# A change to a kernel

A Trainium2 kernel in raw Bass. Each change is traced through the code before it is run; then its result is given, and at the end why.

## The inputs

From the reference program:

~~~python
D_MODEL = 1024
BATCH = 1
SEQ = 512
DEPTH = 1
DEC_BATCH = 8
DEC_SEQ = 4
PAST_LEN = 2048
PAGE_SIZE = 128
D_MIX = D_MODEL
NSA_WIDTH = D_MIX // 2
GM_WIDTH = D_MIX - NSA_WIDTH
HEAD_DIM = 64
N_HEADS = NSA_WIDTH // HEAD_DIM
N_KV = 2
HPG = N_HEADS // N_KV
KV_WIDTH = N_KV * HEAD_DIM
L_BLK = 64
N_SEL = 16
WINDOW = 512
WIN_QBLK = 128
SEL_QBLK = 16
CMP_HIDDEN = 2 * HEAD_DIM
GM_DIM = 64
GM_GROUPS = GM_WIDTH // GM_DIM
CHUNK = 128
N_EGROUPS = 4
EXPERTS_PER_GROUP = 4
N_EXPERTS = N_EGROUPS * EXPERTS_PER_GROUP
TOP_K = 2
EXPERT_HIDDEN = 512
N_PROJ = NSA_WIDTH + 6 * KV_WIDTH + 3 * N_HEADS + 2 * GM_WIDTH
EPS = 1e-6
NEG_INF = -1e30
kernel_name = 'hymba_gmlp_nsa_hmoe_step'
~~~

The reference program's inputs, by name, type and shape:

~~~text
x_prompt: float32 [1, 512, 1024]
x_sample: float32 [8, 4, 1024]
cache_cmp_kv: float32 [1, 160, 128, 2, 2, 64]
cache_sel_kv: float32 [1, 160, 128, 2, 2, 64]
state_win_kv: float32 [1, 8, 512, 2, 2, 64]
page_table: int32 [8, 16]
norm1_g: float32 [1, 1024]
w_in: float32 [1, 1024, 2328]
pe_cmp: float32 [1, 2, 64, 64]
w_cmp1: float32 [1, 2, 4096, 128]
w_cmp2: float32 [1, 2, 128, 64]
gm_ln_g: float32 [1, 8, 64]
gm_ln_b: float32 [1, 8, 64]
w_spatial: float32 [1, 8, 128, 128]
b_spatial: float32 [1, 8, 128]
out_norm_g: float32 [1, 1024]
w_out: float32 [1, 1024, 1024]
norm2_g: float32 [1, 1024]
w_router_group: float32 [1, 1024, 4]
b_router_group: float32 [1, 4]
w_router_expert: float32 [1, 1024, 16]
b_router_expert: float32 [1, 16]
w_gate_e: float32 [1, 16, 1024, 512]
w_up_e: float32 [1, 16, 1024, 512]
w_down_e: float32 [1, 16, 512, 1024]
final_norm_g: float32 [1024]
~~~

## The kernel

This version passes the check below. Parts that the changes do not touch are left out, as marked.

~~~python
from contextlib import ExitStack
import numpy as np
import concourse.bass as bass
from concourse import mybir
F32 = mybir.dt.float32
I32 = mybir.dt.int32
U32 = mybir.dt.uint32
ALU = mybir.AluOpType
ACT = mybir.ActivationFunctionType
AX = mybir.AxisListType.X
P = 128
D = 1024
KD = D // P
SEQ = 512
NB, NT = 8, 4
NS = NB * NT
TOK = SEQ + NS
PT = SEQ // P
TILES = PT + 1
ROWS = [P] * PT + [NS]
# ... lines 21 to 26 left out
WIN = 512
NPOOL = 160
W = 512
GM = 8
CUT = [(0, 512), (512, 1024), (1024, 1304), (1816, 2328), (1304, 1816)]
BLK_Q, BLK_KC, BLK_KW, BLK_V, BLK_U = range(5)
WIN_SLOT = (4, 5, 4, 5, 5)
WIN_AT = (0, 0, 1024, 0, 0)
# ... lines 35 to 39 left out
E, EH = 16, 512
FE = EH // P
CAP = 128
MIDDLE_CAP = 96
LIGHT_CAP = 64
FIXED = 2
HEAVY = (E - FIXED) // 2
FULL_AT = (6, 8)
FULL = len(FULL_AT)
PASSES = 1 + -(-(TOK - LIGHT_CAP) // CAP)
EPS = 1e-6
def is_light(n):
    return FIXED <= n < E - 3 and n % 2 == 1 or n in (E - 2, E - 1)
def cap_of(n):
    if n < FIXED or n in FULL_AT or n >= E:
        return CAP
    return LIGHT_CAP if is_light(n) else MIDDLE_CAP
BIG = 1e30
FAR = 1 << 20
HALF = NB // 2
SLOT = 4096
# ... lines 61 to 68 stand in the diff
C_PB = C_GM + 2
C_PM = C_PB + PT * 64
# ... lines 71 to 86 stand in the diff
    c = np.zeros((P, C_ND), np.float32)
    p = np.arange(P)
    c[:, C_ID:C_ID + P] = np.eye(P)
    c[:, C_ONE:C_ONE + P] = 1
    c[:, C_TRI:C_TRI + P] = p[:, None] <= p[None, :]
    b, g, h, t = p // 32, p // 16 % 2, p // 4 % 4, p % 4
    same = (b[:, None] == b) & (g[:, None] == g) & (t[:, None] == t)
    c[:, C_HS:C_HS + P] = same
    head = g * HPG + h
    slope = slopes()[head]
    for hf in range(2):
        token = (hf * HALF + b) * NT + t
        for r in range(P):
            c[token[r], C_SG + hf * P + r] = 1
            c[r, C_SO + (hf * H + head[r]) * NS + token[r]] = 1
# ... lines 102 to 113 left out
    q = np.arange(NS)
    c[:NS, C_WS:C_WS + NS] = (q[:, None] // NT == q // NT) & (q[:, None] <= q)
    c[:, C_IE:C_IE + E] = np.arange(E)
    for hh in range(H):
        own = slice(64 * (hh // HPG), 64 * (hh // HPG) + 64)
        c[own, C_QF + hh % HPG] = slopes()[0] / slopes()[hh]
# ... lines 120 to 125 left out
    c[:, C_CU:C_CU + NS] = np.where(mine & (back >= 0), slope[:, None] * back, BIG)
    dist = now[:, None] - (PAST - WIN + np.arange(WIN))
    c[:, C_WB:C_WB + WIN] = np.where(dist <= WIN, slope[:, None] * dist, BIG)
    at = np.arange(FIXED, E)
    light = np.array([is_light(n) for n in at])
    full = np.array([cap_of(n) == CAP for n in at])
    middle = ~light & ~full
    c[:, C_SX:C_SX + E - FIXED] = np.select([full, middle], [np.cumsum(full) - 1, FULL + np.cumsum(middle) - 1],
# ... lines 134 to 140 left out
def hybrid_layer(nc, t, o):
    scratch_h2 = nc.dram_tensor("h2_rows", (TOK, D), F32, kind="Internal").ap()
    scratch_x3 = nc.dram_tensor("x3_rows", (TOK + CAP, D), F32, kind="Internal").ap()
    with ExitStack() as ctx:
# ... lines 145 to 147 left out
        def sem(name):
            if name not in sems:
                sems[name] = ctx.enter_context(nc.semaphore(name))
            return sems[name]
        ring = sb("ring", [P, 6, SLOT])
# ... lines 153 to 156 left out
        kvn = sb("kvn", [P, TILES, W])
        ugr = sb("ugr", [P, TILES * W])
        vnr = sb("vnr", [P, TILES * W])
        tabs = sb("tabs", [P, 4096])
        work = sb("work", [P, 3072])
        cst = sb("cst", [P, C_ND])
# ... lines 163 to 179 left out
        slot_row = kcs[:, 0:CAP]
        slot_row_i = kcs[:, P:P + CAP].bitcast(I32)
# ... lines 182 to 188 left out
        pb = [ps[:, i, :] for i in range(8)]
        ident = cst[:, C_ID:C_ID + P]
        ones = cst[:, C_ONE:C_ONE + P]
# ... lines 192 to 199 left out
        w1 = ring[:, 0:2, :].rearrange("p s (l h) -> p s l h", h=P)
        hc = work[:, 0:1024].rearrange("p (c n) -> p c n", c=2)
        xp = ring[:, 4, 0:1024].rearrange("p (i c l n) -> p c i l n", i=PT, c=2, l=32)
# ... lines 203 to 206 left out
        lng = tabs[:, 0:512]
        lnb = tabs[:, 512:1024]
        wst = tabs[:, 1024:2048].rearrange("p (g n) -> p g n", g=GM)
        lsq = tabs[:, 2048:2560]
        wss = tabs[0:NS, 2560:2816].rearrange("p (g n) -> p g n", g=GM)
        bst = tabs[:, 2816:2824]
        bss = tabs[0:NS, 2824:2832]
        lst = tabs[:, 2832:2872]
# ... lines 215 to 222 left out
        prob = [tabs[:, 1024 * k:1024 * (k + 1)].rearrange("p (g n) -> p g n", g=G) for k in range(3)]
        pts = [xr[:, 3072 + 1024 * k:4096 + 1024 * k].rearrange("p (g n) -> p g n", g=G) for k in range(2)]
        xc = rt[:, 224:352]
        distance = tabs[:, 3072:3584]
        oT = [tabs[:, 3584:4096], xr[:, 2048:2560]]
# ... lines 228 to 231 left out
        g2 = tabs[:, 0:1024]
        h2 = [tabs[:, 1024 * (1 + k):1024 * (2 + k)] for k in range(2)]
        h2T = tabs[:, 3072:4096].rearrange("p (c n) -> p c n", c=KD)
# ... lines 235 to 242 left out
        kvf = kvn[:, :, :].rearrange("p i n -> p (i n)")
        ye = [kvf[:, 1024 * k:1024 * (k + 1)] for k in range(2)]
# ... lines 245 to 249 left out
        h_light = qf[:, 1792:2048]
        hT_middle = qf[:, 0:384]
        sg_middle = qf[:, 1024:1408]
        h_middle = kwT[:, 0:384]
        slot_w_high = slots[:, 2 * PASSES * E:2 * PASSES * E + E]
# ... lines 255 to 261 stand in the diff
        picked = work[:, 768:768 + (E - FIXED) ** 2].rearrange("p (i e) -> p i e", e=E - FIXED)
        count_key = work[:, 1024:1024 + E - FIXED]
        rank = work[:, 1040:1040 + E - FIXED]
        caps = vcp[:, 0:E]
        excess = work[:, 1072:1072 + E]
        in_place = work[:, 1088:1088 + E - FIXED]
# ... lines 268 to 270 left out
        expert_at = ints[:, 32:32 + E - FIXED]
        SPREAD = ((0, 0), (0, 1), (1, 0), (1, 1), (4, 0), (4, 1), (2, 0), (2, 1), (3, 0), (3, 1))
        SUMMED = [[SPREAD.index((i, n)) + 1 for n in range(2)] for i in range(TILES)]
        SUM_BANK = (0, 2, 4, 6, 0)
        NORM_ORDER = (0, 1, 2, 4, 3)
        NORMED = [NORM_ORDER.index(i) for i in range(TILES)]
        gf = [buf[:, PT * W:TILES * W] for buf in (ugr, vnr)]
        y_last = tabs[:, 1024:2048]
        token_row = work[:, 0:TOK]
        rows_of_last = cst[:, C_SL:C_SL + TOK]
        down_slots = ([ring[:, 0, D * f:D * f + D] for f in range(FE)], [ring[:, 1, D * f:D * f + D] for f in range(FE)],
                      [work[:, D:2 * D], work[:, 2 * D:3 * D], xr[:, SLOT:SLOT + D], cst[:, C_HS:C_HS + D]])
# ... lines 283 to 294 left out
        def after(eng, name, value):
            if not isinstance(value, int) or value > 0:
                eng.wait_ge(sem(name), value)
        def is_split(n):
            return cap_of(n) < CAP
        def split_before(n):
            return sum(is_split(m) for m in range(n))
        def expert_units(b, first, eng, last, ahead=None):
            def unit(e, half, par):
                return e, b * E + e, par, b * (E // 2) + half
            def turn(*u):
                if ahead is not None:
                    ahead(*unit(*u))
            turn(0, 0, 0)
            first(*unit(0, 0, 0))
            turn(1, 0, 1)
            first(*unit(1, 0, 1))
            turn(2, 1, 0)
            last(*unit(0, 0, 0))
            first(*unit(2, 1, 0))
            turn(3, 1, 1)
            last(*unit(1, 0, 1))
            with eng.Fori(1, E // 2 - 1) as m:
                first(*unit(2 * m + 1, m, 1))
                turn(2 * m + 2, m + 1, 0)
                last(*unit(2 * m, m, 0))
                first(*unit(2 * m + 2, m + 1, 0))
                turn(2 * m + 3, m + 1, 1)
# ... lines 323 to 352 left out
        ORDER = (0, 1, 2, PT, 3)
        block = ctx.enter_context(nc.Block())
        @block.sync
        def _(sp):
            def load(dst, src, name):
                sp.dma_start(dst, src).then_inc(sem(name), 16)
# ... lines 359 to 365 left out
            wv = ring[:, WIN_SLOT[BLK_Q], 0:KD * (b - a)].rearrange("p (k n) -> p k n", k=KD)
# ... lines 367 to 379 left out
            load(lng, t["ln_g"].to_broadcast([P, 512]), "gm_in")
            load(lnb, t["ln_b"].to_broadcast([P, 512]), "gm_in")
            load(tabs[:, 1024:2048], t["ws_t"], "gm_in")
            load(tabs[0:NS, 2560:2816], t["ws_s"], "gm_in")
            load(bst, t["bs_t"], "gm_in")
            load(bss, t["bs_s"], "gm_in")
            load(distance, t["alibi"][:, 0:512], "alibi_in")
# ... lines 387 to 401 left out
            def state(hf):
                load(ring[:, STATE_SLOT[hf], :].rearrange("p (q n) -> p q n", q=HALF),
                     t["win"][hf * HALF:(hf + 1) * HALF].rearrange("q p n -> p q n"),
                     "ring_in%d" % STATE_SLOT[hf])
            def selected(hf, part=slice(0, 256), held=None):
                for q in range(0, HALF, 2):
                    load_pages(sp, held[q] if hf else page_numbers(sp, PAGES * q), t["sel_pages"], ring[:, SEL_SLOT[q], :],
                               "sel_in%d" % q, part)
            wo = ring[:, 4:6, :].rearrange("p s n -> p (s n)").rearrange("p (k n) -> p k n", k=KD)
            def w_out(half):
                k = KD // 2 * half
                load(wo[:, k:k + KD // 2, :], t["w_out"][k * P:k * P + KD // 2 * P, :].rearrange("(k p) n -> p k n", p=P),
                     "ring_in%d" % (4 + half))
            def x_rows(i, name):
                load(x2[0:ROWS[i], i, :], t["x"][i * P:i * P + ROWS[i], :], name)
# ... lines 417 to 436 left out
            load(wr, t["w_router"], "vectors_in")
            load(br, t["b_router"].to_broadcast([P, 20]), "vectors_in")
            load(g2, t["g2"].to_broadcast([P, D]), "vectors_in")
            NEAR = 5
            def slab(name, e):
                if isinstance(e, int):
                    return t[name][e]
                return t[name][bass.ds(e, 1), :, :].rearrange("o p n -> (o p) n")
            def gate(e, n, par, turn):
                after(sp, "g_mm", n)
                load(ring[:, WG[par], :], slab("w_gate", e), "wg_in%d" % par)
            def gate_in_turn(e, n):
                after(sp, "g_mm", n - 2)
                load(gate_slots[n % 3], slab("w_gate", e), "wg_in%d" % (n % 3))
            def up(e, n, par, turn):
# ... lines 452 to 458 stand in the diff
                up(e, n, par, turn)
            def down(e, n, par, turn):
                after(sp, "y_mm", 2 * n)
                load(ring[:, WD[par], :], slab("w_down", e), "wd_in%d" % par)
            gate_in_turn(0, 0)
# ... lines 464 to 475 stand in the diff
                return sp.value_load(expert_at[0:1, n - FIXED:n - FIXED + 1], min_val=0, max_val=E - 1)
            placed = {FIXED: expert_of(FIXED)}
            gate_in_turn(placed[2], 2)
            sp.wait_ge(sem("logit_mm"), TILES)
            for k in range(2):
                sp.wait_ge(sem("h2_out%d" % k), 16 * (3 - k))
# ... lines 482 to 487 stand in the diff
                    for f in range(FE):
                        load(down_slots[n % 3][f], slab("w_down", placed[n])[:, D * f:D * f + D], "wd_last%d" % f)
                    return
                if n % 3 < 2:
                    load(ring[:, n % 3, :], slab("w_down", placed[n]), "wd_in%d" % (n % 3))
# ... lines 493 to 505 stand in the diff
                    down_in_turn(n - 1)
            down_in_turn(E - 1)
            sp.wait_ge(sem("flag_ready"), 1)
            more = sp.value_load(ints[0:1, 80:81], min_val=0, max_val=1)
            with sp.If(more != 0):
# ... lines 511 to 513 left out
            for i in range(TILES):
                if i == PT:
                    sp.wait_ge(sem("y_mm"), 2 * E - 2)
                load(x2[0:ROWS[i], i, :], scratch_x3[i * P:i * P + ROWS[i], :], "x3_in%d" % min(i, 3))
# ... lines 518 to 522 left out
            for n in range(2):
                sp.wait_ge(sem("out_ready"), TILES + n)
                sp.dma_start(o[0][i * P:(i + 1) * P, W * n:W * n + W], x2[:, i, W * n:W * n + W]).then_inc(sem("stored"), 16)
            sp.wait_ge(sem("stored"), 16 * (TILES + 1))
        @block.tensor
        def _(te):
            def mm(out, lhsT, rhs, start=True, stop=True):
                return nc.tensor.matmul(out, lhsT, rhs, start=start, stop=stop)
# ... lines 531 to 539 left out
            def compress(s):
# ... lines 541 to 551 left out
                raw = ring[:, 2:5, :].rearrange("p s n -> p (s n)")[:, 0:256 * count].rearrange(
# ... lines 553 to 568 left out
            turn = {BLK_Q: 4, BLK_KC: 3, BLK_KW: 1}
            def lanes(hf):
                return [(slice(32 * q, 32 * q + 32), hf * HALF + q) for q in range(HALF)]
            def project(n):
# ... lines 573 to 579 left out
                wv = ring[:, WIN_SLOT[nb], WIN_AT[nb]:WIN_AT[nb] + KD * (b - a)].rearrange("p (k n) -> p k n", k=KD)
# ... lines 581 to 636 left out
            def window_turned(hf):
# ... lines 638 to 642 left out
                nc.tensor.transpose(pb[SMALL][0:32, 0:128], pwin[:, WIN:WINW], ident).then_inc(sem("win_turned"), 1)
# ... lines 644 to 831 left out
            for g in range(GM):
                ins = mm(pb[6][0:NS, 64 * g:64 * g + 64], wss[:, g, :], vn[0:NS, PT, 64 * g:64 * g + 64])
# ... lines 834 to 838 left out
            def mix_turn(r):
                i = ORDER[r]
# ... lines 841 to 850 left out
                ins.then_inc(sem("mix_used"), 1)
            wo = ring[:, 4:6, :].rearrange("p s n -> p (s n)").rearrange("p (k n) -> p k n", k=KD)
            def out_product(r, n):
                i = ORDER[r]
                if n == 0:
# ... lines 856 to 858 left out
                    after(te, "x2_ready", 2 * r if r and ORDER[r - 1] == PT else 2 * r - 1)
                else:
                    after(te, "x2_ready", 2 * r)
                if i == PT:
                    for k in range(KD):
                        for q in range(4):
                            ins = mm(pb[4][NS * q:NS * q + NS, 0:256], mixT[r % 2][:, k, 0:NS],
# ... lines 866 to 869 left out
                for k in range(KD):
                    ins = mm(pb[4 + n][:, :], mixT[r % 2][:, k, :], wo[:, k, W * n:W * n + W], k == 0, k == KD - 1)
                ins.then_inc(sem("out_mm"), 1)
            def rows_in_columns(r, h):
                i = ORDER[r]
# ... lines 875 to 880 left out
                for k in range(4):
                    ins = nc.tensor.transpose(pb[2 + h][:, P * k:P * k + rows],
                                              x2[0:rows, i, W * h + P * k:W * h + P * k + P], ident[0:rows, 0:rows])
                ins.then_inc(sem("x2_turned"), 1)
            def router(r):
                rows = ROWS[ORDER[r]]
# ... lines 887 to 893 stand in the diff
                    ins = mm(pb[7][0:rows, 0:24], h2T[:, k, 0:rows], wrg[:, k, :], k == 0, k == KD - 1)
                ins.then_inc(sem("logit_mm"), 1)
            oh = rt[:, 188:268].rearrange("p (i e) -> p i e", e=E)
            run = rt[:, 268:284]
            def positions(r):
                te.wait_ge(sem("onehot_ready"), r + 1)
                after(te, "in_slot", r)
                if r:
                    mm(pb[6][:, E * r:E * r + E], ones, run, True, False)
                ins = mm(pb[6][:, E * r:E * r + E], cst[:, C_TRI:C_TRI + P], oh[:, r, :], r == 0, True)
# ... lines 904 to 907 left out
            def tokens_in_slots(r, first=0):
                te.wait_ge(sem("in_slot"), first + r + 1)
                rows = ROWS[ORDER[r]]
                for k in range(2):
                    ins = mm(pb[1][0:CAP, 0:E], in_slot[0:rows, r, k, 0:CAP],
# ... lines 913 to 915 left out
            def weights_in_slots():
                for r in range(TILES):
                    rows = ROWS[ORDER[r]]
                    for k in range(2):
                        ins = mm(pb[7][0:CAP, 128:128 + E], in_slot[0:rows, r, k, 0:CAP],
                                 slot_of[0:rows, r, k, 1, :], r == 0 and k == 0, r == PT and k == 1)
                ins.then_inc(sem("slot_mm"), 1)
            for v in range(LAST + 4):
                if 0 < v <= LAST:
                    scores(v)
                for piece in AFTER_SCORES.get(v, ()):
# ... lines 927 to 937 left out
                for piece in AFTER_ALL.get(v, ()):
# ... lines 939 to 942 left out
            for hh in range(H):
                for hf in range(2):
                    at = C_SO + (hf * H + hh) * NS
                    ins = mm(pb[3][0:NS, 64 * hh:64 * hh + 64], cst[:, at:at + NS], osm[:, hf, :], hf == 0, hf == 1)
            ins.then_inc(sem("osamp_mm"), 1)
# ... lines 948 to 985 left out
            weights_in_slots()
            def rows_turned(e, n, par, turn, cap=CAP):
                te.wait_ge(sem("xe_in%d" % par), 16 * (turn + 1))
                after(te, "xt_ready", 2 * n)
                for k in range(KD):
# ... lines 991 to 996 stand in the diff
                    after(te, "h_ready", n)
                else:
                    te.wait_ge(sem("hl_ready"), light_done)
# ... lines 1000 to 1020 stand in the diff
                te.wait_ge(sem("h_ready"), n + 1)
                if in_turn:
                    te.wait_ge(sem("wd_in%d" % (n % 3)), DOWN_LOADS[n % 3] * (n // 3 + 1))
                    wv = down_slots[n % 3]
                else:
                    te.wait_ge(sem("wd_in%d" % par), 16 * (turn - E // 2 + len(range(par, E - 1, 3)) + 1))
                    wv = down_slots[par]
                after(te, "y_out0", n - 1)
                after(te, "y_out1", n - 1)
                for c in range(2):
                    for f in range(FE):
                        ins = mm(pb[4 + 2 * par + c][0:cap, :], he[par][:, f, 0:cap], wv[f][:, W * c:W * c + W], f == 0, f == FE - 1)
                    ins.then_inc(sem("y_mm"), 1)
            def light_gate_up(n):
                te.wait_ge(sem("xt_ready"), 2 * n + 2)
                if is_split(n - 1):
                    te.wait_ge(sem("hl_ready"), split_before(n))
                else:
                    te.wait_ge(sem("h_ready"), n)
                for bank, done in ((2, "g_mm"), (3, "u_mm")):
                    if bank == 2:
# ... lines 1042 to 1048 stand in the diff
                        for q in range(2):
                            ins = mm(pb[bank][64 * q:64 * q + 64, 0:256], xeT[n % 2][:, k, 0:LIGHT_CAP],
                                     wv[:, k, 256 * q:256 * q + 256], k == 0, k == KD - 1)
                    ins.then_inc(sem(done), 1)
            def light_turned(n):
                te.wait_ge(sem("hl_ready"), split_before(n) + 1)
# ... lines 1055 to 1059 left out
            def light_down(n):
# ... lines 1061 to 1065 left out
                wv = down_slots[n % 3]
                for f in range(FE):
# ... lines 1068 to 1070 left out
                    for d in range(2):
                        ins = mm(pb[4 + 2 * (n % 2)][64 * d:64 * d + 64, :], hT_light[:, P * c + 64 * q:P * c + 64 * q + LIGHT_CAP],
                                 wv[f][:, W * d:W * d + W], f == 0, f == FE - 1)
# ... lines 1074 to 1076 left out
            def middle_gate_up(n):
                te.wait_ge(sem("xt_ready"), 2 * n + 2)
                if is_split(n - 1):
                    te.wait_ge(sem("hl_ready"), split_before(n))
                else:
                    te.wait_ge(sem("h_ready"), n)
                for bank, done in ((2, "g_mm"), (3, "u_mm")):
                    if bank == 2:
# ... lines 1085 to 1091 stand in the diff
                        for q in range(2):
                            mm(pb[bank][64 * q:64 * q + 64, 0:256], xeT[n % 2][:, k, 0:64],
                               wv[:, k, 256 * q:256 * q + 256], k == 0, k == KD - 1)
                    for k in range(KD):
                        for q in range(4):
                            ins = mm(pb[bank][32 * q:32 * q + REST, 256:384], xeT[n % 2][:, k, 64:MIDDLE_CAP],
                                     wv[:, k, 128 * q:128 * q + 128], k == 0, k == KD - 1)
# ... lines 1099 to 1106 left out
            def middle_down(n):
                te.wait_ge(sem("h_ready"), n + 1)
                te.wait_ge(sem("wd_in%d" % (n % 3)), DOWN_LOADS[n % 3] * (n // 3 + 1))
                wv = down_slots[n % 3]
                for f in range(FE):
                    q, c = divmod(f, 2)
                    for d in range(2):
                        ins = mm(pb[4 + 2 * (n % 2)][64 * d:64 * d + 64, :], hT_middle[:, P * c + 64 * q:P * c + 64 * q + 64],
                                 wv[f][:, W * d:W * d + W], f == 0, f == FE - 1)
                ins.then_inc(sem("y_mm"), 1)
                for f in range(FE):
                    for d in range(4):
                        ins = mm(pb[5 + 2 * (n % 2)][32 * d:32 * d + REST, 0:256], hT_middle[:, 256 + 32 * f:256 + 32 * f + REST],
                                 wv[f][:, 256 * d:256 * d + 256], f == 0, f == FE - 1)
# ... lines 1121 to 1123 left out
            def first_of(n):
                if is_light(n):
                    light_gate_up(n)
                elif is_split(n):
# ... lines 1128 to 1130 left out
            def last_of(n):
                if is_light(n):
                    light_down(n)
                elif is_split(n):
# ... lines 1135 to 1144 left out
            for n in range(2, E - 1):
# ... lines 1146 to 1150 left out
                elif is_split(n):
# ... lines 1152 to 1157 left out
            def last_expert_spread(i, n):
                j = SUMMED[i][n] - 1
                te.wait_ge(sem("last_rows"), 2)
                te.wait_ge(sem("y_out%d" % n), E)
                bank = pb[SUM_BANK[i] + n]
                if i == PT:
                    te.wait_ge(sem("x3_summed"), SUMMED[0][n])
                    for q in (2 * n, 2 * n + 1):
                        ins = mm(bank[NS * (q % 2):NS * (q % 2) + NS, 0:256], rows_of_last[:, SEQ:TOK],
# ... lines 1167 to 1193 left out
        def _(act):
# ... lines 1195 to 1383 left out
            def mix_square(i, junk):
                act.wait_ge(sem("mix_sq"), TILES + ORDER.index(i))
# ... lines 1386 to 1389 left out
            def mixed(r):
                rows = ROWS[ORDER[r]]
                act.wait_ge(sem("mix_used"), r + 1)
# ... lines 1393 to 1436 left out
            act.wait_ge(sem("osamp_mm"), 1)
            nc.scalar.copy(ov[0:NS, PT, :], pb[3][0:NS, :]).then_inc(sem("osamp_out"), 1)
# ... lines 1439 to 1463 left out
            def rows_out(n):
# ... lines 1465 to 1467 left out
                cap = cap_of(n)
                nc.scalar.copy(xeT[par][:, 0:4, 0:cap], pb[0][:, :].rearrange("p (k n) -> p k n", k=4)[:, :, 0:cap]
                               ).then_inc(sem("xt_ready"), 1)
            def silu(n):
# ... lines 1472 to 1474 left out
                cap = cap_of(n)
# ... lines 1476 to 1481 left out
                A(sg[par][:, :, 0:cap], pb[2][:, :].rearrange("p (f n) -> p f n", f=FE)[:, :, 0:cap], ACT.Silu).then_inc(sem("silu"), 1)
            def y_out(n):
# ... lines 1484 to 1486 left out
                cap = cap_of(n)
# ... lines 1488 to 1496 left out
                A(y_to(n)[:, 0:512], pb[4 + 2 * par][0:cap, :], ACT.Copy, scale=slot_w[0:cap, n:n + 1]).then_inc(sem("y_out0"), 1)
# ... lines 1498 to 1538 left out
        def _(dve):
# ... lines 1540 to 1555 left out
            dve.sem_inc(sem("rs_ready"), 1)
# ... lines 1557 to 1561 left out
            dve.sem_inc(sem("rs_ready"), 1)
            def position_bias():
# ... lines 1564 to 1572 left out
                dve.sem_inc(sem("pacc_ready"), 1)
            def turned(t):
# ... lines 1575 to 1594 left out
                if t == TILES - 1:
# ... lines 1596 to 1602 left out
                    dve.sem_inc(sem("qbd_ready"), 1)
# ... lines 1604 to 1613 left out
            dve.sem_inc(sem("gate_ready"), 1)
# ... lines 1615 to 1641 left out
            dve.sem_inc(sem("gm_ready"), 1)
# ... lines 1643 to 1649 left out
            def gating_samples():
# ... lines 1651 to 1657 left out
                dve.sem_inc(sem("gm_done"), 1)
# ... lines 1659 to 1668 left out
            def small_scores(hf):
# ... lines 1670 to 1676 left out
                ttr(pc, out[:, 0:32], cst[:, C_SB:C_SB + BLKS], mc).then_inc(sem("cmp_biased"), 1)
# ... lines 1678 to 1689 left out
            def importance(hf):
# ... lines 1691 to 1699 left out
                if hf == 1:
                    V.tensor_tensor(penalty, penalty, cst[:, C_BL:C_BL + BLKS], ALU.add).then_inc(sem("penalty_ready"), 1)
# ... lines 1702 to 1814 left out
            V.tensor_tensor(vcp[:, :].rearrange("p (h d) -> p h d", h=H),
                            small[:, 96:160][:, None, :].to_broadcast([P, H, HD]),
                            cst[:, C_VM:C_VM + H][:, :, None].to_broadcast([P, H, HD]), ALU.mult
# ... lines 1818 to 1831 left out
            def mix_mean(part):
                link(V.tensor_scalar(part, part, 1.0 / W, EPS, ALU.mult, ALU.add))
# ... lines 1834 to 1842 left out
            for v in range(LAST + 6):
# ... lines 1844 to 1856 left out
                for piece in AFTER_ALL.get(v, ()):
                    sampled(*piece)
            link(V.memset(small[:, 0:64], 1.0))
            dve.sem_inc(sem("attn_done"), 1)
# ... lines 1861 to 1879 left out
            nowhere = work[0:CAP, 2460:2460 + E]
            def routing_prepared():
                dve.wait_ge(sem("vectors_in"), 48)
                link(V.memset(work[:, 2240:2456], 0.0))
                link(V.memset(brg[:, 4:8], -BIG))
                for a, b, n in ((0, 0, 4), (4, 8, E)):
                    V.tensor_tensor(wrg[:, :, b:b + n], wr[:, :, a:a + n],
# ... lines 1887 to 1893 stand in the diff
                dve.wait_ge(sem("iota"), 2)
                V.tensor_copy(slot_row, slot_row_i)
                link(V.tensor_copy(token, ints[:, 20:25]))
                link(V.tensor_scalar(token, token, 1.0, None, ALU.add))
                link(V.tensor_scalar(empty_row, token[:, 0:1], float(TOK), None, ALU.add))
            def residual(r, n):
                i = ORDER[r]
                if n == 0 and r == 0:
                    dve.wait_ge(sem("x_in0"), 48)
                elif n == 0 and r == 2:
                    dve.wait_ge(sem("x_in1"), 64)
                dve.wait_ge(sem("out_mm"), 2 * r + n + 1)
                if i == PT:
                    for q in (2 * n, 2 * n + 1):
                        v = x2[0:NS, PT, 256 * q:256 * q + 256]
                        ins = V.tensor_tensor(v, pb[4][NS * q:NS * q + NS, 0:256], v, ALU.add)
                else:
                    v = x2[:, i, W * n:W * n + W]
                    ins = V.tensor_tensor(v, pb[4 + n][:, :], v, ALU.add)
                ins.then_inc(sem("x2_ready"), 1)
            def norm_of(r):
                i = ORDER[r]
# ... lines 1916 to 1920 left out
            def normed(r):
                i = ORDER[r]
# ... lines 1923 to 1928 left out
            def columns_out(r):
                rows = ROWS[ORDER[r]]
                dve.wait_ge(sem("x2_turned"), 2 * r + 2)
                after(dve, "logit_mm", r)
                V.tensor_copy(h2T[:, 4:8, 0:rows],
                              pb[3][:, :].rearrange("p (k n) -> p k n", k=4)[:, :, 0:rows]).then_inc(sem("x2T_ready"), 1)
            def chosen_of(r):
                i = ORDER[r]
# ... lines 1937 to 1945 left out
                link(V.tensor_tensor(le.rearrange("p (g e) -> p g e", g=4), lg[:, 8:24].rearrange("p (g e) -> p g e", g=4),
                                     mask4[:, :, None].to_broadcast([P, 4, 4]), ALU.add))
# ... lines 1948 to 1962 left out
            def placed(r):
                dve.wait_ge(sem("pos_mm"), r + 1)
                link(V.tensor_tensor(prod, chosen[:, r, :, :],
                                     pb[6][:, None, E * r:E * r + E].to_broadcast([P, 2, E]), ALU.mult))
# ... lines 1967 to 2012 left out
            dve.sem_inc(sem("rt_shifted"), 1)
            placed(4)
            def tokens_from(found, dst, step):
                cap, cols = found.shape
# ... lines 2017 to 2024 left out
            def weight_table(b):
                dve.wait_ge(sem("slot_mm"), 2 * b + 2)
                V.tensor_copy(slot_w[0:CAP, E * b:E * b + E], pb[7][0:CAP, 128:128 + E]).then_inc(sem("slots_ready"), 1)
# ... lines 2028 to 2060 left out
            def overflow_flag():
# ... lines 2062 to 2065 left out
                link(V.scalar_tensor_tensor(out=caps[:, FIXED:E], in0=caps[:, FIXED:E], scalar=float(LIGHT_CAP),
# ... lines 2067 to 2080 left out
            V.tensor_tensor(slot_of[:, :, :, 1, :], chosen, wk[:, :, :, None].to_broadcast([P, TILES, 2, E]), ALU.mult
                            ).then_inc(sem("weights_ready"), 1)
            experts_ranked()
            def rows_out(n):
                par = n % 2
                dve.wait_ge(sem("xt_mm"), n + 1)
                after(dve, "u_mm", n - 1)
                cap = cap_of(n)
                V.tensor_copy(xeT[par][:, 4:8, 0:cap], pb[1][:, :].rearrange("p (k n) -> p k n", k=4)[:, :, 0:cap]
                              ).then_inc(sem("xt_ready"), 1)
            def multiplied(n):
                par = n % 2
                dve.wait_ge(sem("u_mm"), n + 1)
                dve.wait_ge(sem("silu"), n + 1)
                cap = cap_of(n)
                if cap < CAP:
                    after(dve, "hl_turned", split_before(n if same_kind(n) else n - 1))
                    if cap == LIGHT_CAP:
# ... lines 2099 to 2103 left out
                after(dve, "y_mm", 2 * n - 2)
                V.tensor_tensor(he[par][:, :, 0:cap], sg[par][:, :, 0:cap], pb[3][:, :].rearrange("p (f n) -> p f n", f=FE)[:, :, 0:cap], ALU.mult
# ... lines 2106 to 2114 left out
            def y_out(n):
                dve.wait_ge(sem("y_mm"), 2 * n + 2)
                if n not in (E - 2, E - 1):
                    after(dve, "y_added", 16 * adds_to(n - 1))
                cap = cap_of(n)
                par = n % 2
                if cap == MIDDLE_CAP:
# ... lines 2122 to 2128 left out
                if cap == LIGHT_CAP:
# ... lines 2130 to 2132 left out
                V.tensor_scalar(y_to(n)[:, 512:1024], pb[5 + 2 * par][0:cap, :], slot_w[0:cap, n:n + 1], None, ALU.mult
                                ).then_inc(sem("y_out1"), 1)
            def last_expert_rows():
                dve.wait_ge(sem("iota"), 3)
                V.tensor_copy(token_row, token_row_i).then_inc(sem("last_rows"), 1)
                dve.wait_ge(sem("last_rows"), 1)
                V.tensor_copy(last_slot[0:LIGHT_CAP, :], slot_tokens[0:LIGHT_CAP, E - 1:E])
# ... lines 2140 to 2145 stand in the diff
                    placed_tables()
                    overflow_flag()
                    dve.wait_ge(sem("slots_ready"), 3)
                for n in range(E * b, E * b + E - 1):
                    rows_out(n + 1)
                    multiplied(n)
                    if n > E * b:
# ... lines 2153 to 2159 stand in the diff
                if b == 0:
                    split_columns(E - 1)
            experts(0)
            more = dve.value_load(ints[0:1, 80:81], min_val=0, max_val=1)
            y_out(E - 1)
            def summed(i, n):
# ... lines 2166 to 2170 left out
                if i == PT:
                    for q in (2 * n, 2 * n + 1):
                        v = x2[0:NS, PT, 256 * q:256 * q + 256]
                        ins = V.tensor_tensor(v, bank[NS * (q % 2):NS * (q % 2) + NS, 0:256], v, ALU.add)
                else:
                    v = x2[:, i, W * n:W * n + W]
                    ins = V.tensor_tensor(v, bank, v, ALU.add)
                ins.then_inc(sem("x3_summed"), 1)
            def last_norm(i):
# ... lines 2180 to 2183 left out
                if i in (2, 3):
                    for n in range(2):
                        ins = V.scalar_tensor_tensor(out=x2[:, i, W * n:W * n + W], in0=pb[SUM_BANK[i] + n], scalar=rs,
                                                     in1=gf[n], op0=ALU.mult, op1=ALU.mult)
                        if i == 3 or n == 1:
                            ins.then_inc(sem("out_ready"), 1)
                else:
                    for n in range(2):
                        v = x2[0:rows, i, W * n:W * n + W]
                        ins = V.scalar_tensor_tensor(out=v, in0=v, scalar=rs, in1=gf[n][0:rows, :],
                                                     op0=ALU.mult, op1=ALU.mult)
                    ins.then_inc(sem("out_ready"), 1)
            def sums_and_norms():
                dve.wait_ge(sem("vectors_in"), 80)
# ... lines 2198 to 2214 left out
            with dve.Else():
                V.tensor_tensor(over_shift, chosen, caps[:, None, None, :].to_broadcast([P, TILES, 2, E]), ALU.mult
# ... lines 2217 to 2220 left out
                for b in range(1, PASSES):
                    if b == 1:
                        ins = V.tensor_tensor(rt[:, 440:450], rt[:, 440:450], over_by, ALU.subtract)
                    else:
                        ins = V.tensor_scalar(rt[:, 440:450], rt[:, 440:450], -float(CAP), None, ALU.add)
# ... lines 2226 to 2237 left out
        def _(po):
# ... lines 2239 to 2269 left out
            po.dma_start(o[8], vn[0:NS, PT, :]).then_inc(sem("kv_out"), 16)
# ... lines 2271 to 2283 left out
            nc.gpsimd.iota(slot_row_i, pattern=[[1, CAP]], base=1, channel_multiplier=0).then_inc(sem("iota"), 1)
# ... lines 2285 to 2299 left out
            po.wait_ge(sem("mix_used"), TILES)
# ... lines 2301 to 2303 left out
            po.dma_start(scratch_x3[TOK:TOK + CAP, :], xe[0][0:CAP, :]).then_inc(sem("x2_out"), 16)
# ... lines 2305 to 2310 left out
            def gathered(n):
# ... lines 2312 to 2314 left out
                cap = cap_of(n)
# ... lines 2316 to 2318 left out
            def added(n):
# ... lines 2320 to 2324 left out
                cap = cap_of(n)
                po.indirect_dma_start(scratch_x3, bass.IndirectOffsetOnAxis(slot_tokens[0:cap, n:n + 1].bitcast(U32), 0),
                                      ye[n % 2][0:cap, :], None, compute_op=ALU.add, bounds_check=last_token, oob_is_err=False).then_inc(sem("y_added"), 16)
# ... lines 2328 to 2342 left out
            with po.If(more == 0):
                po.wait_ge(sem("y_added"), 16 * (E - 2))
                po.sem_inc(sem("y_all"), 1)
            with po.Else():
# ... lines 2347 to 2350 left out
                po.sem_inc(sem("y_all"), 1)
# ... lines 2352 to 2406 left out
~~~

## The check

Each version is built for the chip and then run in the instruction-level simulator with its race detector on. The run must end, and the outputs must be finite and agree with the reference within bounds. A version can fail by a data race, a semaphore race, a deadlock, NaN or inf, wrong values, a read of memory that it has not written, or a refusal by the build. The simulator fills memory that was never written with NaN and refuses most reads of bytes that still belong to an earlier tile.

## Change 1, to the kernel above

~~~diff
--- before.py
+++ after.py
@@ -61,8 +61,10 @@
 CURW = NS
 SELW = PAST + CURW
 WINW = WIN + CURW
-C_ID, C_ONE, C_TRI, C_HS = 0, 128, 256, 384
-C_SG = 512
+C_ID, C_ONE, C_TRI, C_IE = 0, 128, 256, 384
+C_SX = C_IE + E
+C_HS = C_SX + E - FIXED
+C_SG = C_HS + P
 C_SO = C_SG + 256
 C_HM = C_SO + 512
 C_GM = C_HM + 24
@@ -71,16 +73,14 @@
 C_SB = C_PM + PT * 64
 C_VM = C_SB + BLKS
 C_WS = C_VM + H
-C_IE = C_WS + NS
-C_QF = C_IE + E
+C_QF = C_WS + NS
 C_QI = C_QF + HPG
 C_SL = C_QI + HPG
 C_OF = C_SL + H
 C_BL = C_OF + L
 C_CU = C_BL + BLKS
 C_WB = C_CU + CURW
-C_SX = C_WB + WIN
-C_ND = C_SX + E - FIXED
+C_ND = C_WB + WIN
 def slopes():
     return np.exp2(-np.arange(1, H + 1, dtype=np.float64))
 def constants():
@@ -255,7 +255,15 @@
         slot_w_rest = slots[:, 2 * PASSES * E + E:2 * PASSES * E + 2 * E]
         WG, WU, WD = (2, 4), (3, 5), (0, 1)
         gate_slots = (ring[:, 2, :], ring[:, 4, :], xr[:, 0:SLOT])
-        up_slots = (ring[:, 3, :], ring[:, 5, :], tabs[:, :])
+        up_slots = (ring[:, 5, :], ring[:, 3, :], tabs[:, :])
+        up_spare = (kvf[:, 0:SLOT // 2], cst[:, C_HS:C_HS + SLOT // 2])
+        def up_weights(n):
+            if n == 1:
+                return [up_spare[k // 4][:, EH * (k % 4):EH * (k % 4) + EH] for k in range(KD)]
+            whole = up_slots[n % 3] if n else ring[:, WU[0], :]
+            return [whole[:, EH * k:EH * k + EH] for k in range(KD)]
+        def whole_weights(slot):
+            return [slot[:, EH * k:EH * k + EH] for k in range(KD)]
         found_rows = work[:, 0:E]
         heavier = work[:, 256:256 + (E - FIXED) ** 2].rearrange("p (e j) -> p e j", e=E - FIXED)
         placing = work[:, 512:512 + (E - FIXED) ** 2].rearrange("p (i e) -> p i e", e=E - FIXED)
@@ -452,7 +460,14 @@
                 after(sp, "u_mm", n)
                 load(ring[:, WU[par], :], slab("w_up", e), "wu_in%d" % par)
             def up_in_turn(e, n):
-                after(sp, "u_mm", n - 2)
+                if n == 0:
+                    load(ring[:, WU[0], :], slab("w_up", e), "wu_in1")
+                    return
+                if n == 1:
+                    load(up_spare[0], slab("w_up", e)[:, 0:SLOT // 2], "spare_in")
+                    load(up_spare[1], slab("w_up", e)[:, SLOT // 2:SLOT], "spare_in")
+                    return
+                after(sp, "u_mm", {2: 0, 3: 0, 4: 1}.get(n, n - 2))
                 load(up_slots[n % 3], slab("w_up", e), "wu_in%d" % (n % 3))
             def gate_up(e, n, par, turn):
                 gate(e, n, par, turn)
@@ -464,12 +479,14 @@
             up_in_turn(0, 0)
             for n in range(FIXED):
                 load(ring[:, n, :], slab("w_down", n), "wd_in%d" % n)
+            sp.wait_ge(sem("osamp_mm"), 1)
+            up_in_turn(1, 1)
+            sp.wait_ge(sem("mix_used"), ORDER.index(PT) + 1)
+            for n in range(2):
+                load(gf[n], t["gf"][:, W * n:W * n + W].to_broadcast([P, W]), "vectors_in")
             sp.wait_ge(sem("out_mm"), 2 * TILES)
             gate_in_turn(1, 1)
-            for n in range(2):
-                load(gf[n], t["gf"][:, W * n:W * n + W].to_broadcast([P, W]), "vectors_in")
             sp.wait_ge(sem("xe_in0"), 16)
-            up_in_turn(1, 1)
             sp.wait_ge(sem("x2_out"), 16 * (TILES + 1))
             sp.wait_ge(sem("experts_placed"), 1)
             def expert_of(n):
@@ -482,6 +499,8 @@
             up_in_turn(placed[2], 2)
             for n in range(FIXED + 1, E):
                 placed[n] = expert_of(n)
+                if n == FIXED + 1:
+                    up_in_turn(placed[n], n)
             def down_in_turn(n):
                 after(sp, "y_mm", 2 * n - 4)
                 if n == E - 1:
@@ -493,13 +512,17 @@
                     return
                 if n == FIXED:
                     sp.wait_ge(sem("flag_ready"), 1)
+                    sp.wait_ge(sem("u_mm"), 2)
                 for f in range(FE):
                     load(down_slots[2][f], slab("w_down", placed[n])[:, D * f:D * f + D], "wd_in2")
             for n in range(FIXED + 1, E):
                 if n == E - 1:
                     down_in_turn(n - 1)
+                if n == FIXED + 2:
+                    up_in_turn(placed[n], n)
                 gate_in_turn(placed[n], n)
-                up_in_turn(placed[n], n)
+                if n > FIXED + 2:
+                    up_in_turn(placed[n], n)
                 if FIXED + 1 < n <= NEAR:
                     down_in_turn(n - 2)
                 if NEAR <= n < E - 1:
@@ -887,7 +910,6 @@
                 te.wait_ge(sem("x2T_ready"), 2 * (r + 1))
                 if r == 0:
                     te.wait_ge(sem("combined"), 8)
-                    te.wait_ge(sem("router_ready"), 1)
                 else:
                     te.wait_ge(sem("logit_out"), r)
                 for k in range(KD):
@@ -991,6 +1013,13 @@
                     ins = nc.tensor.transpose(pb[k // 4][:, P * (k % 4):P * (k % 4) + cap],
                                               xe[par][0:cap, P * k:P * k + P], ident[0:cap, 0:cap])
                 ins.then_inc(sem("xt_mm"), 1)
+            def up_in(n):
+                if n == 0:
+                    te.wait_ge(sem("wu_in1"), 16)
+                elif n == 1:
+                    te.wait_ge(sem("spare_in"), 32)
+                else:
+                    te.wait_ge(sem("wu_in%d" % (n % 3)), 16 * (n // 3 + (n % 3 > 0)))
             def gate_up(e, n, par, turn, light_done=None, cap=CAP, in_turn=False):
                 te.wait_ge(sem("xt_ready"), 2 * n + 2)
                 if light_done is None:
@@ -1000,21 +1029,20 @@
                 for bank, done in ((2, "g_mm"), (3, "u_mm")):
                     if bank == 3:
                         if in_turn:
-                            te.wait_ge(sem("wu_in%d" % (n % 3)), 16 * (n // 3 + 1))
-                            weights = up_slots[n % 3]
+                            up_in(n)
+                            wv = up_weights(n)
                         else:
-                            te.wait_ge(sem("wu_in%d" % par), 16 * (turn - E // 2 + len(range(par, E, 3)) + 1))
-                            weights = ring[:, WU[par], :]
+                            te.wait_ge(sem("wu_in%d" % par), 16 * (turn - E // 2 + len(range(par, E, 3)) + (par > 0)))
+                            wv = whole_weights(ring[:, WU[par], :])
                     elif in_turn:
                         te.wait_ge(sem("wg_in%d" % (n % 3)), 16 * (n // 3 + 1))
-                        weights = gate_slots[n % 3]
+                        wv = whole_weights(gate_slots[n % 3])
                     else:
                         te.wait_ge(sem("wg_in%d" % par), 16 * (turn - E // 2 + len(range(par, E, 3)) + 1))
-                        weights = ring[:, WG[par], :]
-                    wv = weights.rearrange("p (k f) -> p k f", k=KD)
+                        wv = whole_weights(ring[:, WG[par], :])
                     for f in range(FE):
                         for k in range(KD):
-                            ins = mm(pb[bank][:, CAP * f:CAP * f + cap], wv[:, k, P * f:P * f + P],
+                            ins = mm(pb[bank][:, CAP * f:CAP * f + cap], wv[k][:, P * f:P * f + P],
                                      xeT[par][:, k, 0:cap], k == 0, k == KD - 1)
                     ins.then_inc(sem(done), 1)
             def down(e, n, par, turn, cap=CAP, in_turn=False):
@@ -1042,7 +1070,7 @@
                         te.wait_ge(sem("wg_in%d" % (n % 3)), 16 * (n // 3 + 1))
                         weights = gate_slots[n % 3]
                     else:
-                        te.wait_ge(sem("wu_in%d" % (n % 3)), 16 * (n // 3 + 1))
+                        up_in(n)
                         weights = up_slots[n % 3]
                     wv = weights.rearrange("p (k f) -> p k f", k=KD)
                     for k in range(KD):
@@ -1085,7 +1113,7 @@
                         te.wait_ge(sem("wg_in%d" % (n % 3)), 16 * (n // 3 + 1))
                         weights = gate_slots[n % 3]
                     else:
-                        te.wait_ge(sem("wu_in%d" % (n % 3)), 16 * (n // 3 + 1))
+                        up_in(n)
                         weights = up_slots[n % 3]
                     wv = weights.rearrange("p (k f) -> p k f", k=KD)
                     for k in range(KD):
@@ -1887,7 +1915,6 @@
                                     vec[:, 2 * KD:3 * KD][:, :, None].to_broadcast([P, KD, n]), ALU.mult)
                     ins = V.tensor_copy(brg[:, b:b + n], br[:, a:a + n])
                 link(ins)
-                dve.sem_inc(sem("router_ready"), 1)
                 V.memset(gmax, BIG)
                 V.memset(best8, BIG)
                 link(V.memset(rt[:, 0:120], 0.0))
@@ -2140,6 +2167,7 @@
                 link(V.tensor_copy(last_slot[LIGHT_CAP:2 * LIGHT_CAP, :], slot_tokens[0:LIGHT_CAP, E - 2:E - 1]))
                 V.tensor_scalar(rows_of_last, token_row, last_slot, None, ALU.is_equal
                                 ).then_inc(sem("last_rows"), 1)
+                dve.wait_ge(sem("last_rows"), 2)
             def experts(b):
                 rows_out(E * b)
                 if b == 0:
@@ -2153,7 +2181,7 @@
                         y_out(n - 1)
                     if is_split(n):
                         split_columns(n)
-                    if n == 0:
+                    if n == 1:
                         last_expert_rows()
                 y_out(E * b + E - 2)
                 multiplied(E * b + E - 1)
~~~

### Trace

1. The hunks, in order.
- Constants: C_IE=384, C_SX=400, C_HS=414, C_SG=542; C_IE and C_SX leave their old places.
- Slots: `up_slots` becomes ring 5, ring 3, tabs. `up_spare` is kvf 0:2048 and cst 414:2462. `up_weights` and `whole_weights` return lists of eight [P,512] slices.
- sp `up_in_turn`: expert 0 goes to ring 3 on wu_in1, expert 1 to the spare on spare_in, and u_mm thresholds change for 2, 3 and 4.
- sp order: the expert 1 load follows osamp_mm; the gf loads follow mix_used 4; up 3 and up 4 move earlier; down 2 gains u_mm 2.
- te: the router_ready wait goes; `up_in` and list indexing arrive; later-pass thresholds for wu_in change.
- dve: the router_ready increment goes; `last_expert_rows` moves to n==1 and gains a last_rows wait.

2. Constant layout. C_SO=798, C_HM=1310, C_GM=1334, C_PB=1336, C_PM=1592, C_SB=1848. With BLKS=32, as `out[:, 0:32]` beside `C_SB + BLKS` shows, C_VM=1880, C_WS=1888, C_QF=1920, C_QI=1924, C_SL=1928, C_OF=1936. After L come BL, CU and WB, which give C_ND = 1936+L+32+32+512 = 2512+L. The spare ends at 2462, so it is inside. `rows_of_last` is 1928:2472, also inside. The rows `c[:, C_IE:...]` and `c[:, C_SX:...]` write through the names, so they follow the move.

3. Which constants are needed after the spare load? The printed late readers are ident (0:128), ones (128:256) and C_TRI (256:384); C_IE and C_SX, whose readers are not printed, now follow them. All lie below 414. C_SO is read by the osamp matmuls, whose last one increments osamp_mm, and sp waits for that. TensorE matmuls complete in program order, as the Trainium skill's TensorE page states, so earlier score matmuls are done too. Earlier DVE readers such as C_VM and C_SB feed attention. Some DVE bodies are left out, so a late reader among them cannot be excluded.

4. kvf 0:2048 is kvn tiles 0 to 3. Does anything still read them at osamp_mm? The PE users come before, in program order. An output DMA out of kvn on the Pool queue, if one exists, is in the omitted lines, along with its wait. No printed line shows a conflict. This point stays open.

5. ye[0] and ye[1] share those bytes. The first writer is y_out(0). On DVE it runs after multiplied(1), which does `dve.wait_ge(sem("u_mm"), n + 1)` = 2, so expert 1's up matmuls have finished. On ACT it waits for y_mm of expert 0. The order visible in `expert_units` is first(1) before last(0), so that y_mm follows u_mm 2; the in-turn calls for n=0 and 1 are omitted.

6. cst bytes after the spare. down_slots[2][3] is cst 414:1438, written by down_in_turn(2). It now has `sp.wait_ge(sem("u_mm"), 2)`, so expert 1 has been consumed. `rows_of_last` overlaps the spare in 1928:2462; its writer follows multiplied(1), thus u_mm 2. That is what the move from n==0 closes. It does not meet 414:1438.

7. Slot reuse for up weights.
- n=0: ring 3, no wait, the same bytes as before.
- n=2: tabs, threshold 0; the sp waits on logit_mm TILES and h2_out stand in front as before.
- n=3: ring 5, threshold 0; its earlier contents are w_out, and `out_mm` 2*TILES was awaited.
- n=4: ring 3, held by expert 0, u_mm 1.
- n=5: tabs, u_mm 3, expert 2 done. n=6: ring 5, u_mm 4, expert 3 done. n=15: ring 5, u_mm 13, expert 12 done.

8. Semaphore counts. wu_in1 gets 16 from n=0, 32 from n=4, 48 from n=7; `up_in(4)` waits 16*(1+1)=32. wu_in0 gets 16 from n=3; `up_in(3)` waits 16*1. wu_in2: n=2 waits 16*(0+1)=16. spare_in has two loads, and 32 demands both. Is the load of 4 in flight with that of 0? No, u_mm 1 stands between.

9. Later passes. Parity 0: first pass leaves n=3,6,9,12,15, five loads; the turn 8 threshold is 0+6+0=6, the sixth. Parity 1: n=0,4,7,10,13, five; the threshold is 5+1=6. Both are exact. WU is ring 3/5 and `after(sp,"u_mm",n)` with n≥16 frees them.

10. Deadlock by reorder? sp: up 3; gate 3 (g_mm 1); then up 4 (u_mm 1), gate 4 (g_mm 2), down 2 (flag_ready, u_mm 2). Experts 0 and 1 have gate, up and down weights issued before any of these. u_mm 2 needs spare_in, wg_in1, rows and expert 0's h_ready. flag_ready comes from overflow_flag after rows_out(0), which needs xt_mm only. The osamp_mm wait needs attention, and mix_used 4 needs w_out, already issued. No cycle appears.

11. router_ready removal. What orders wrg before router(0)? The wait `x2T_ready >= 2` needs DVE's columns_out(0), since DVE's print shows one increment per r and `after(dve, "logit_mm", r)` holds back later ones; ACT's matching copy is omitted. If routing_prepared is called before columns_out(0), its `link(ins)` has completed and the edge is redundant. The call site is omitted.

12. gf loads. They write tile PT of ugr and vnr (2048:2560). mix_turn's fourth turn has ORDER[3]=PT, so its PE read is finished at mix_used 4. Sample gating `vn[0:NS, PT, ...]` is earlier. `po.dma_start(o[8], vn[0:NS, PT, :])` reads the same bytes; the wait that orders it is not printed, and this load now begins earlier than out_mm 10.

13. vectors_in. DVE waits 48 for wr, br and g2; gf brings 80. Could gf increments meet the 48? That depends on whether routing_prepared passes before mix_used 4. out_product(1,0) waits x2_ready 1 from residual(0,0). If mix_turn(3) follows it and routing_prepared precedes residual(0,0), the wait has passed. The calls are omitted, so a semaphore race stays possible but is not shown. The total of 80 for `sums_and_norms` is unchanged.

14. last_rows. The tensor_copy gives 1, the is_equal gives 2, and the added wait for 2 follows its own producer. TensorE waits 2 much later. token_row is work 0:544, clear of down slots at work 1024:3072.

15. Operand shapes: wv[k] is [P,512] and `wv[k][:, P*f:P*f+P]` is [P,128] in SBUF, a legal lhsT. Only in-turn full experts (0, 1, 6, 8) use the list; light and middle keep the rearranged slot.

16. No fault follows from the printed lines. The riskiest new access is the spare load into cst and kvf; `sp.wait_ge(sem("osamp_mm"), 1)` guards its start, and u_mm 2 guards every printed later writer. The remaining doubt is a race with an output DMA or on vectors_in through unprinted order. The forecast is a pass.

Verdict before the run: it passes the check (chance of passing: 70 in 100).

### Result

The version passed the check. It also gave the right result on a Trainium2 chip.

## Why change 1 passed

A near version failed with a semaphore race:

~~~text
SemaphoreRace: PE (I-4645) waits for semaphore $122 wu_in0 >= 16, which can be met by SP (I-2055) (incremented it to 16) and also by SP (I-2100) (incremented it to 32): on hardware the wait may pass after either.
~~~

From that version to this one (the hunks that bear on the fault; 3 others are left out):

~~~diff
--- before.py
+++ after.py
@@ -462,9 +462,9 @@
             def up_in_turn(e, n):
                 if n == 0:
-                    load(ring[:, WU[0], :], slab("w_up", e), "wu_in0")
+                    load(ring[:, WU[0], :], slab("w_up", e), "wu_in1")
                     return
                 if n == 1:
                     load(up_spare[0], slab("w_up", e)[:, 0:SLOT // 2], "spare_in")
-                    load(up_spare[1], slab("w_up", e)[:, SLOT // 2:SLOT], "wu_in1")
+                    load(up_spare[1], slab("w_up", e)[:, SLOT // 2:SLOT], "spare_in")
                     return
                 after(sp, "u_mm", {2: 0, 3: 0, 4: 1}.get(n, n - 2))
@@ -1014,4 +1014,11 @@
                                               xe[par][0:cap, P * k:P * k + P], ident[0:cap, 0:cap])
                 ins.then_inc(sem("xt_mm"), 1)
+            def up_in(n):
+                if n == 0:
+                    te.wait_ge(sem("wu_in1"), 16)
+                elif n == 1:
+                    te.wait_ge(sem("spare_in"), 32)
+                else:
+                    te.wait_ge(sem("wu_in%d" % (n % 3)), 16 * (n // 3 + (n % 3 > 0)))
             def gate_up(e, n, par, turn, light_done=None, cap=CAP, in_turn=False):
                 te.wait_ge(sem("xt_ready"), 2 * n + 2)
@@ -1023,10 +1030,8 @@
                     if bank == 3:
                         if in_turn:
-                            te.wait_ge(sem("wu_in%d" % (n % 3)), 16 * (n // 3 + 1))
-                            if n == 1:
-                                te.wait_ge(sem("spare_in"), 16)
+                            up_in(n)
                             wv = up_weights(n)
                         else:
-                            te.wait_ge(sem("wu_in%d" % par), 16 * (turn - E // 2 + len(range(par, E, 3)) + 1))
+                            te.wait_ge(sem("wu_in%d" % par), 16 * (turn - E // 2 + len(range(par, E, 3)) + (par > 0)))
                             wv = whole_weights(ring[:, WU[par], :])
                     elif in_turn:
~~~

The easiest break is two up-weight loads on one semaphore that can both be outstanding while the matmul queue waits for the first. In the near version expert 0 loaded with `"wu_in0"`. Expert 3 also uses wu_in0, and `{2: 0, 3: 0, 4: 1}` gives it no wait on u_mm. Nothing then put expert 3's increment to 32 after PE's wait for 16 or after expert 0's increment to 16, and the message names that kind of pair: I-2055 made it 16, I-2100 made it 32. In the printed `up_in_turn` the second load on wu_in0, the one that brings it to 32, is expert 3's.

The passing version loads expert 0 with `"wu_in1"`. The next user is expert 4, held by u_mm 1, which expert 0's up product raises only after PE passed `te.wait_ge(sem("wu_in1"), 16)`. On wu_in0 expert 3 is now first, and expert 6 follows at u_mm 4, after expert 3's product. Expert 1 has spare_in alone: two loads, and one wait for the full 32, so neither can stand in for the other. The near version's wait for expert 1 at wu_in1 16 had the same weakness against expert 4, likely; its message does not name it.

The deciding rule comes from the message: a wait must not be one that different unordered increments can meet. The DMA page of the Trainium skill gives the same hazard for two DMAs in flight that share a semaphore.

The trace in hindsight. The forecast was right. Step 8 decided it, with "u_mm 1 stands between" the loads of experts 0 and 4; it did not ask the same of wu_in0, though step 7's u_mm 4 for expert 6 closes that. Step 1 is false in "u_mm thresholds change for 2, 3 and 4": for expert 2 the old n-2 is 0 and the map gives 0, so only 3 and 4 change, from 1 and 2 to 0 and 1. Step 15 is false in "Only in-turn full experts (0, 1, 6, 8) use the list": the branch of `gate_up` that is not in turn, for the later passes, also takes its slices from `whole_weights`; the operand shapes are the same there, so nothing breaks. Steps 3, 4, 11, 12 and 13 rested partly on left-out lines. The pass settles, for the checker, the doubts over kvn readers, the o[8] output and the vectors_in wait for 48.

To carry over. When a load is moved earlier by lowering its wait, list every load on its semaphore and check that each next increment is ordered after the consumer's wait for the previous ones or after those previous increments themselves, or that one wait takes the full count of them all, not only that the buffers are free.
